# A change to a kernel

A Trainium2 kernel in Tile. Each change is traced through the code before it is run; then its result is given, and at the end why.

## The inputs

From the reference program:

~~~python
D_MODEL = 1024
BATCH = 1
SEQ = 512
DEPTH = 1
CHUNK = 64
N_PREV_CHUNKS = 8
HEAD_DIM = 64
N_HEADS_A = 8
REL_CLIP = 128
N_HEADS_B = 8
N_KV_B = 2
N_IDX_HEADS = 8
IDX_DIM = 64
TOPK_MAX = 256
Q_BLOCK = 128
ROPE_THETA = 500000.0
ROT_DIM = HEAD_DIM // 4
D_FF = 2816
EPS = 1e-6
WIDTH_A = N_HEADS_A * HEAD_DIM
WIDTH_B = N_HEADS_B * HEAD_DIM
WIDTH_KV_B = N_KV_B * HEAD_DIM
SPLIT_SIZES = (WIDTH_A, WIDTH_A, WIDTH_A,
               WIDTH_B, WIDTH_KV_B, WIDTH_KV_B,
               N_IDX_HEADS * IDX_DIM, IDX_DIM,
               N_IDX_HEADS,
               D_MODEL, D_MODEL)
D_IN = sum(SPLIT_SIZES)
N_MIXERS = 2
SB_HEADS = 16
SB_HEAD_DIM = D_MODEL // SB_HEADS
LRU_WIDTH = D_MODEL
LRU_BLOCKS = 16
LRU_BLOCK_W = LRU_WIDTH // LRU_BLOCKS
LRU_C = 8.0
CONV_W = 4
NORM_EPS = 1e-6
_drawn_inputs = setup_inputs
def setup_inputs(seed=0):
    out = dict(first_inputs(seed))
    for name, value in second_inputs(seed + 1).items():
        if name != "x":
            out[name + "_2"] = value
    return out
def setup_inputs(seed=0):
    import zlib
    import numpy as np
    out = dict(_drawn_inputs(seed))
    spreads = {}
    factors = {'n1_g': 4.362,
     'n2_g': 4.548,
     'rel_bias': 4.402,
     'n3_g': 6.512,
     'l0_ff1_norm_2': 6.249,
     'l0_mix_norm_2': 4.459,
     'l0_sb_q_norm_2': 8.0,
     'l0_sb_k_norm_2': 8.0,
     'l0_ff2_norm_2': 8.0}
    for name, (base, spread) in spreads.items():
        noise = np.random.default_rng([zlib.crc32(name.encode()), seed]).standard_normal(out[name].shape)
        drawn = base * np.exp(spread * noise) if base else spread * noise
        out[name] = __import__('jax').numpy.asarray(drawn.astype(out[name].dtype))
    for name, factor in factors.items():
        out[name] = (out[name] * factor).astype(out[name].dtype)
    return out
~~~

## The kernel

This version passes the check below.

~~~python
from contextlib import ExitStack
import numpy as np
import concourse.bass as bass
import concourse.tile as tile
from concourse import mybir
from concourse._compat import with_exitstack
F32 = mybir.dt.float32
F32R = mybir.dt.float32r
AF = mybir.ActivationFunctionType
OP = mybir.AluOpType
PSUM = bass.MemoryType.PSUM
P = 128
S = 512
D = 1024
KD = 8
DFF = 2816
NF = 22
EPS = 1e-6
NEG = -1e30
TAKEN = -3e38
T_QI, T_KI, T_QA, T_KA, T_QB, T_KB, T_GA, T_GB = 0, 4, 5, 9, 13, 17, 18, 26
N_T = 34
VCOLS = 648
VH = 324
G_N1, G_N2, G_N3, G_NF, G_F1, G_MX, G_F2 = range(7)
class Flow:
    def __init__(self):
        self.t = 0
        self.due = []
        self.dense = None
    def at(self, delay, fn):
        self.due.append((self.t + delay, fn))
    def fire(self):
        while True:
            now = [d for d in self.due if d[0] <= self.t]
            if not now:
                return
            self.due = [d for d in self.due if d[0] > self.t]
            for _, fn in now:
                fn()
    def pull(self, n):
        for _ in range(n):
            got = 0 if self.dense is None else next(self.dense, 0)
            self.t += 1
            self.fire()
            if got == 0:
                self.dense = None
            if got != 1:
                return False
        return True
    def settle(self):
        while self.due:
            self.t += 1
            self.fire()
@with_exitstack
def block_kernel(ctx: ExitStack, tc: tile.TileContext, a, out):
    nc = tc.nc
    dve, act, pe, pool = nc.vector, nc.scalar, nc.tensor, nc.gpsimd
    consts = ctx.enter_context(tc.tile_pool(name="consts", bufs=1))
    wpool = ctx.enter_context(tc.tile_pool(name="wpool", bufs=3))
    slots = ctx.enter_context(tc.tile_pool(name="slots", bufs=NSLOT))
    small = ctx.enter_context(tc.tile_pool(name="small", bufs=12))
    psum = ctx.enter_context(tc.tile_pool(name="psum", bufs=8, space=PSUM))
    if MANUAL is not None:
        ctx.enter_context(tc.manual_schedule(**MANUAL))
    def sl(dt=F32):
        return slots.tile([P, S], dt, name="sl", tag="sl")
    def bank():
        return psum.tile([P, S], F32, name="ps", tag="ps")
    plan = []
    for n in range(2 * NF):
        plan.append((a["f1_in"][n], 1024))
    def out_chunks(w):
        for m in range(KD):
            for k0, nk in ((0, 8), (8, 8), (16, 6)):
                plan.append((w[m][:, k0 * P:(k0 + nk) * P], nk * P))
    def v_chunks(w, half):
        for c0, nk in ((0, 3), (3, 3), (6, 2)):
            plan.append((w[half][:, c0 * VH:(c0 + nk) * VH], nk * VH))
    def sv_chunks(half):
        for c in range(4):
            plan.append((a["sb_v"][half][:, c * 1024:(c + 1) * 1024], 1024))
    out_chunks(a["f1_out"])
    v_chunks(a["mix_v"], 0)
    for n in MIX_HEAD:
        plan.append((a["mix_t"][n], 1024))
    v_chunks(a["mix_v"], 1)
    for n in MIX_BODY:
        plan.append((a["mix_t"][n], 1024))
    for m in range(KD):
        plan.append((a["br"][m][:, :512], 512))
    for m in range(KD):
        plan.append((a["br"][m][:, 512:], 512))
    for m in range(KD):
        plan.append((a["w_out"][m], 1024))
    for n in range(2 * NF):
        plan.append((a["f2_in"][n], 1024))
    out_chunks(a["f2_out"])
    for n in range(2 * NF):
        plan.append((a["f3_in"][n], 1024))
    out_chunks(a["f3_out"])
    for kind, n in SB_ORDER:
        if kind == "v":
            sv_chunks(n)
        else:
            plan.append((a["sb_qk"][n], 1024))
            plan.append((a["sb_qk"][8 + n], 1024))
    for m in range(KD):
        plan.append((a["sb_o"][m], 1024))
    for n in range(2 * NF):
        plan.append((a["f4_in"][n], 1024))
    out_chunks(a["f4_out"])
    raws, ready, taken = [], [], [0]
    def load_ahead(most=SPLIT_AHEAD + RAW_BUFS):
        while len(raws) < len(plan) and len(raws) < taken[0] + most:
            src, n = plan[len(raws)]
            raw = wpool.tile([P, 1024], F32, name="wraw", tag="wraw", bufs=RAW_BUFS)
            nc.sync.dma_start(raw[:, :n], src)
            raws.append(raw)
    def split_ahead(most=SPLIT_AHEAD):
        while len(ready) < len(plan) and len(ready) < taken[0] + most:
            c = len(ready)
            raw, n = raws[c], plan[c][1]
            wh = wpool.tile([P, 1024], F32R, name="wh", tag="wh", bufs=SPLIT_AHEAD + 1)
            wl = wpool.tile([P, 1024], F32R, name="wl", tag="wl", bufs=SPLIT_AHEAD + 1)
            act.activation(wh[:, :n], raw[:, :n], AF.Copy)
            dve.tensor_tensor(wl[:, :n], raw[:, :n], wh[:, :n].bitcast(F32), op=OP.subtract)
            ready.append((wh, wl))
            raws[c] = None
            load_ahead()
    def weight(src, n):
        c = taken[0]
        assert str(plan[c][0]) == str(src) and plan[c][1] == n, (c, plan[c], src)
        got = ready[c]
        ready[c] = None
        taken[0] = c + 1
        load_ahead()
        return got
    def split(x):
        h = sl(F32R)
        l = sl(F32R)
        act.activation(h, x, AF.Copy)
        dve.tensor_tensor(l, x, h.bitcast(F32), op=OP.subtract)
        return h, l
    def mm3(ps, wh, wl, xh, xl, start, stop):
        pe.matmul(ps, wh, xh, start=start, stop=False)
        pe.matmul(ps, wh, xl, start=False, stop=False)
        pe.matmul(ps, wl, xh, start=False, stop=stop)
    x = [consts.tile([P, S], F32, name=f"x{k}") for k in range(KD)]
    gains = consts.tile([P, 58], F32, name="gains")
    nc.scalar.dma_start(gains, a["gains"])
    load_ahead(1)
    for k in range(KD):
        nc.sync.dma_start(x[k], a["x"][k])
    load_ahead()
    cmat = consts.tile([P, 4 * P], F32, name="cmat")
    nc.scalar.dma_start(cmat, a["cmat"])
    ones = cmat[:, 0:P]
    ident = cmat[:, P:2 * P]
    later = cmat[:, 2 * P:3 * P]
    halves = cmat[:, 3 * P:4 * P]
    act.preload_act_table_set("natural_log_exp_and_others")
    def gain(n, k):
        return gains[:, n * 8 + k:n * 8 + k + 1]
    epst = consts.tile([P, 1], F32, name="epst")
    dve.memset(epst, EPS)
    def rsqrt(out_t, ps, scale):
        y = sl()
        act.activation(y, ps, AF.Ln, scale=scale, bias=epst)
        act.activation(y, y, AF.Exp, scale=-0.5)
        t = sl()
        dve.scalar_tensor_tensor(t, y, -0.5 * scale, y, op0=OP.mult, op1=OP.mult)
        dve.scalar_tensor_tensor(t, ps, EPS / scale, t, op0=OP.add, op1=OP.mult)
        dve.scalar_tensor_tensor(out_t, t, 1.5, y, op0=OP.add, op1=OP.mult)
    class Norm:
        def __init__(self):
            self.acc = None
        def add(self, t, scale=1.0):
            if self.acc is None:
                self.acc = sl()
                act.activation(self.acc, t, AF.Square, scale=scale)
            else:
                sq = sl()
                act.activation(sq, t, AF.Square, scale=scale)
                dve.tensor_tensor(self.acc, self.acc, sq, op=OP.add)
        def total(self):
            ps = bank()
            pe.matmul(ps, ones, self.acc, start=True, stop=True)
            return ps
        def rstd(self):
            ps = self.total()
            act.preload_act_table_set("natural_log_exp_and_others")
            r = sl()
            rsqrt(r, ps, 1.0 / D)
            return r
    def scaled_split(t, g):
        h = sl(F32R)
        l = sl(F32R)
        act.activation(h, t, AF.Copy, scale=g)
        dve.scalar_tensor_tensor(l, t, g, h.bitcast(F32), op0=OP.mult, op1=OP.subtract)
        return h, l
    def proj(ps, src, n, xs, k0=0, total=KD):
        wh, wl = weight(src, n)
        nk = n // P
        for k in range(nk):
            c = slice(k * P, (k + 1) * P)
            mm3(ps, wh[:, c], wl[:, c], xs[k0 + k][0], xs[k0 + k][1], k0 + k == 0, k0 + k == total - 1)
            if k == nk - 1:
                split_ahead()
            yield 1
    def run(g):
        for _ in g:
            pass
    def ffn(xs, rstd, w_in, w_out, done, lag=2, at=0):
        hid = []
        rs = None
        wait = []
        def finish(pg, pu):
            g = sl()
            dve.tensor_tensor(g, pg, rs, op=OP.mult)
            act.activation(g, g, AF.Silu)
            dve.tensor_tensor(g, pu, g, op=OP.mult)
            hid.append(split(g))
        for f in range(NF):
            pg, pu = bank(), bank()
            run(proj(pg, w_in[2 * f], 1024, xs))
            run(proj(pu, w_in[2 * f + 1], 1024, xs))
            wait.append((pg, pu))
            if f == at:
                rs = rstd()
            if f + 1 >= lag:
                for w in wait:
                    finish(*w)
                wait = []
        for m in range(KD):
            ps = bank()
            for k0, nk in ((0, 8), (8, 8), (16, 6)):
                run(proj(ps, w_out[m][:, k0 * P:(k0 + nk) * P], nk * P, hid, k0, NF))
            t = sl()
            dve.scalar_tensor_tensor(t, ps, 0.5, rs, op0=OP.mult, op1=OP.mult)
            dve.tensor_tensor(x[m], x[m], t, op=OP.add)
            done(m)
    norm = Norm()
    xs = []
    split_ahead(1)
    for k in range(KD):
        xs.append(scaled_split(x[k], gain(G_N1, k)))
    split_ahead()
    for k in range(KD):
        norm.add(x[k])
    later_r = consts.tile([P, P], F32R, name="later_r")
    dve.tensor_copy(later_r, later)
    ones_r = consts.tile([P, P], F32R, name="ones_r")
    dve.tensor_copy(ones_r, ones)
    cc = consts.tile([P, KD], F32, name="cc")
    dve.tensor_tensor(cc, gains[:, G_NF * 8:G_NF * 8 + 8], gains[:, G_F1 * 8:G_F1 * 8 + 8], op=OP.mult)
    qg = consts.tile([P, 1], F32, name="qg")
    dve.tensor_scalar(qg, gains[:, 56:57], 0.125, None, op0=OP.mult)
    adm = consts.tile([P, P], F32, name="adm")
    pool.memset(adm, 0.0)
    pool.memset(adm[0:64, 64:128], NEG)
    nrm2 = Norm()
    hs = []
    def done1(m):
        nrm2.add(x[m])
        hs.append(scaled_split(x[m], gain(G_N2, m)))
    ffn(xs, norm.rstd, a["f1_in"], a["f1_out"], done1, lag=3, at=1)
    F = Flow()
    cs = [sl(), sl()]
    nc.scalar.dma_start(cs[0], a["rope"][0])
    nc.scalar.dma_start(cs[1], a["rope"][1])
    turned = [sl(), sl(), sl()]
    for t in turned:
        pool.memset(t, 0.0)
    def column_of(r, out_c):
        pt = bank()
        for b in range(4):
            pe.transpose(pt[:, b * P:(b + 1) * P], r[:, b * P:(b + 1) * P], ident)
        for b in range(4):
            dve.tensor_copy(out_c[:, b:b + 1], pt[:, b * P:b * P + 1])
    rcol = consts.tile([P, 4], F32, name="rcol")
    state = {}
    T = {}
    def evac(ps, scale=1.0):
        t = sl()
        if scale == 1.0:
            dve.tensor_tensor(t, ps, state["r"], op=OP.mult)
        else:
            dve.scalar_tensor_tensor(t, ps, scale, state["r"], op0=OP.mult, op1=OP.mult)
        return t
    def rope(t, n):
        r = turned.pop(0)
        turned.append(r)
        for b in (0, 64):
            nc.scalar.dma_start(r[b:b + 8, :], t[b + 8:b + 16, :])
            nc.scalar.dma_start(r[b + 8:b + 16, :], t[b:b + 8, :])
        def finish():
            u = sl()
            dve.tensor_tensor(u, r, cs[1], op=OP.mult)
            dve.tensor_tensor(t, t, cs[0], op=OP.mult)
            dve.tensor_tensor(t, t, u, op=OP.add)
            F.at(STACK_LAG, stack)
        def stack():
            if n == T_KI:
                T[n] = split(t)
            elif n == T_KB:
                T[n] = stack_k(t, LOW), stack_k(t, HIGH)
            else:
                T[n] = stack_q(t, LOW), stack_q(t, HIGH)
        F.at(ROPE_LAG, finish)
    def t_tile(n):
        ps = bank()
        yield from proj(ps, a["mix_t"][n], 1024, hs)
        def finish():
            scale = 0.125 if n < T_KI or T_QA <= n < T_KA or T_QB <= n < T_KB else 1.0
            t = evac(ps, scale)
            if n <= T_KI or T_QB <= n <= T_KB:
                F.at(2, lambda: rope(t, n))
            elif T_QA <= n < T_QB:
                F.at(2, lambda: stack_a(t, n))
            else:
                T[n] = t
        F.at(1, finish)
    def stack_a(t, n):
        f = stack_q if n < T_KA else stack_k
        T[n] = f(t, LOW), f(t, HIGH)
    vab = [sl() for _ in range(4)]
    vb = consts.tile([P, 4, 136], F32, name="vb")
    wsc = consts.tile([P, 4, 8], F32, name="wsc")
    def v_tile(half):
        pv = [bank() for _ in range(4)]
        for c0, nk in ((0, 3), (3, 3), (6, 2)):
            wh, wl = weight(a["mix_v"][half][:, c0 * VH:(c0 + nk) * VH], nk * VH)
            for b in range(4):
                for k in range(nk):
                    kk = c0 + k
                    hh, hl = hs[kk][0][:, b * P:(b + 1) * P], hs[kk][1][:, b * P:(b + 1) * P]
                    c = slice(k * VH, (k + 1) * VH)
                    pe.matmul(pv[b][:, :VH], hh, wh[:, c], start=kk == 0, stop=False)
                    pe.matmul(pv[b][:, :VH], hh, wl[:, c], start=False, stop=False)
                    pe.matmul(pv[b][:, :VH], hl, wh[:, c], start=False, stop=kk == KD - 1)
                if b == 3:
                    split_ahead()
                yield 1
        def finish():
            for b in range(4):
                r = rcol[:, b:b + 1]
                if half == 0:
                    dve.tensor_scalar(vb[:, b, :], pv[b][:, :136], r, None, op0=OP.mult)
                    dve.tensor_scalar(vab[b][:, :VH - 136], pv[b][:, 136:VH], r, None, op0=OP.mult)
                else:
                    dve.tensor_scalar(vab[b][:, VH - 136:], pv[b][:, :VH], r, None, op0=OP.mult)
            if half == 0:
                dve.tensor_scalar(wsc, vb[:, :, 128:136], 8.0 ** -0.5, None, op0=OP.mult)
        if half == 0:
            state["r"] = nrm2.rstd()
            F.at(6, lambda: column_of(state["r"], rcol))
            F.at(7, finish)
        else:
            F.at(1, finish)
    def head_dense():
        yield from v_tile(0)
        for n in MIX_HEAD:
            yield from t_tile(n)
    ga = {}
    oa, ob = [None] * 4, [None] * 4
    def body_dense():
        yield from v_tile(1)
        for n in MIX_BODY:
            yield from t_tile(n)
        for m in range(KD):
            ps = bank()
            yield from proj(ps, a["br"][m][:, :512], 512, oa, 0, 4)
            def finish(ps=ps, m=m):
                t = sl()
                act.copy(t, ps)
                ga[m] = t
            F.at(1, finish)
    bmask = [adm, None, None, None]
    def scores():
        rl = {}
        items = [(i, h) for i in (3, 2, 1) for h in range(8)]
        def add(i, h, t):
            n = (i + 1) * P
            dve.scalar_tensor_tensor(bmask[i][:, :n], t[:, :n], wsc[:, i, h:h + 1], bmask[i][:, :n],
                                     op0=OP.mult, op1=OP.add)
        prev = None
        for i, h in items:
            n = (i + 1) * P
            if h == 0:
                bmask[i] = sl()
                pool.memset(bmask[i][:, :n], 0.0)
                pool.memset(bmask[i][0:64, n - 64:n], NEG)
            ps = bank()
            mm_pair(ps, T[T_QI + h // 2][h % 2], T[T_KI], i)
            t = sl()
            act.activation(t[:, :n], ps[:, :n], AF.Relu)
            if prev is not None:
                add(*prev)
            prev = (i, h, t)
            yield 1
        add(*prev)
        yield 1
    def topk():
        for i in (1, 2, 3):
            n = (i + 1) * P
            sc = bmask[i]
            for _ in range(16):
                m8 = small.tile([P, 8], F32, name="m8")
                dve.max(m8, sc[:, :n])
                yield 1
                dve.match_replace(sc[:, :n], m8, sc[:, :n], TAKEN)
                yield 1
            dve.tensor_scalar(sc[:, :n], sc[:, :n], 0.5 * TAKEN, NEG, op0=OP.is_gt, op1=OP.mult)
            yield 1
    def attention(items):
        live = {}
        def front(t, g):
            score, add, v_of, i, emit = items[t]
            n = (i + 1) * P
            ps = bank()
            score(ps, i, g)
            s = sl()
            mx = small.tile([P, 1], F32, name="mx")
            sm = small.tile([P, 1], F32, name="sm")
            dve.tensor_tensor_reduce(s[:, :n], ps[:, :n], add(i, g), -1.0, 3e38, OP.add, OP.min, mx)
            act.activation(s[:, :n], s[:, :n], AF.Exp, bias=mx, scale=-1.0, accum_out=sm)
            live[t, g] = (s, sm)
        def norm_(t, g):
            s, sm = live[t, g]
            n = (items[t][3] + 1) * P
            dve.reciprocal(sm, sm)
            act.activation(s[:, :n], s[:, :n], AF.Copy, scale=sm)
        def turn(t, g):
            s, _ = live[t, g]
            i = items[t][3]
            pt = bank()
            for j in range(i + 1):
                pe.transpose(pt[:, j * P:(j + 1) * P], s[:, j * P:(j + 1) * P], ident)
            st = sl()
            act.copy(st[:, :(i + 1) * P], pt[:, :(i + 1) * P])
            live[t, g] = st
        def back(ts):
            po = bank()
            for b, t in enumerate(ts):
                _, _, v_of, i, _ = items[t]
                for j in range(i + 1):
                    for g, hr in enumerate((LOW, HIGH)):
                        pe.matmul(po[hr, b * P:(b + 1) * P], v_of(j)[:, hr], live[t, g][:, j * P:(j + 1) * P],
                                  start=j == 0, stop=j == i)
            for b, t in enumerate(ts):
                items[t][4](po[:, b * P:(b + 1) * P], items[t][3])
                del live[t, 0], live[t, 1]
        nt = len(items)
        for t in range(nt + BACK + 1):
            for g in range(2):
                if t < nt:
                    front(t, g)
                if TURN <= t < nt + TURN:
                    turn(t - TURN, g)
                if g and t >= BACK and (t - BACK) % 2:
                    back((t - BACK - 1, t - BACK))
                for _ in range(TOPK_STEP):
                    next(tk, 0)
                yield 1
                if t < nt:
                    norm_(t, g)
    def emitter(store, n):
        box = {"n": 0}
        def emit(po, i):
            if not box["n"]:
                box["o"] = sl()
            act.copy(box["o"][:, i * P:(i + 1) * P], po)
            box["n"] += 1
            if box["n"] == 4:
                store[n] = split(box["o"])
        return emit
    LOW, HIGH = slice(0, 64), slice(64, 128)
    def stack_q(t, hr):
        q = sl(F32R)
        lo = HIGH if hr is LOW else LOW
        act.activation(q[hr], t[hr], AF.Copy)
        dve.tensor_tensor(q[lo], t[hr], q[hr].bitcast(F32), op=OP.subtract)
        return q
    def stack_k(t, hr):
        kh, kl = sl(F32R), sl(F32R)
        lo = HIGH if hr is LOW else LOW
        act.activation(kh[hr], t[hr], AF.Copy)
        dve.tensor_tensor(kl[hr], t[hr], kh[hr].bitcast(F32), op=OP.subtract)
        act.activation(kh[lo], t[hr], AF.Copy)
        dve.tensor_tensor(kl[lo], t[hr], kh[hr].bitcast(F32), op=OP.subtract)
        return kh, kl
    def mm_pair(ps, q, k, i):
        n = max((i + 1) * P, 256)
        for x_, part in enumerate(k):
            pe.matmul(ps[:, :n], q[:, i * P:(i + 1) * P], part[:, :n], start=x_ == 0, stop=x_ == 1)
    bias = {}
    def bias_of(h):
        bias[h] = sl()
        nc.gpsimd.dma_start(bias[h], a["bias"][h])
        pool.memset(bias[h][0:64, S - 64:S], NEG)
    items_a, items_b = [], []
    for n in range(4):
        ea, eb = emitter(oa, n), emitter(ob, n)
        def add_a(i, g, n=n):
            h = 2 * n + g
            if i == 0 and h + 2 < 8:
                bias_of(h + 2)
            return bias[h][:, S - (i + 1) * P:]
        for i in range(4):
            items_a.append((lambda ps, i, g, n=n: mm_pair(ps, T[T_QA + n][g], T[T_KA + n][g], i), add_a,
                            lambda j, n=n: vab[j][:, n * P:(n + 1) * P], i, ea))
            items_b.append((lambda ps, i, g, n=n: mm_pair(ps, T[T_QB + n][g], T[T_KB][g], i),
                            lambda i, g: bmask[i][:, :(i + 1) * P], lambda j: vb[:, j, 0:128], i, eb))
    items_b.sort(key=lambda item: item[3])
    F.dense = head_dense()
    while F.pull(1):
        pass
    F.dense = body_dense()
    bias_of(0)
    bias_of(1)
    credit = 0.0
    def weave(side, rate):
        nonlocal credit
        for _ in side:
            credit += rate
            k = int(credit)
            credit -= k
            F.pull(k)
    while T_QI + 3 not in T:
        F.pull(1)
    weave(scores(), RATE_SC)
    while T_KA not in T:
        F.pull(1)
    F.pull(2)
    tk = topk()
    weave(attention(items_a + items_b), RATE_AB)
    while F.pull(1):
        pass
    F.settle()
    mg = []
    def gates(m):
        if m < KD:
            for t in (T[T_GB + m], T[T_GA + m]):
                act.activation(t, t, AF.Sigmoid)
    gates(0)
    gates(1)
    for m in range(KD):
        pb = bank()
        run(proj(pb, a["br"][m][:, 512:], 512, ob, 0, 4))
        gates(m + 2)
        sa, sb = T.pop(T_GA + m), T.pop(T_GB + m)
        pool.tensor_tensor(sa, ga[m], sa, op=OP.mult)
        dve.tensor_tensor(sb, pb, sb, op=OP.mult)
        dve.tensor_tensor(sa, sa, sb, op=OP.add)
        mg.append(split(sa))
    norm = Norm()
    xs = []
    for m in range(KD):
        ps = bank()
        run(proj(ps, a["w_out"][m], 1024, mg))
        dve.tensor_tensor(x[m], ps, x[m], op=OP.add)
        norm.add(x[m])
        xs.append(scaled_split(x[m], gain(G_N3, m)))
    nf, nf1 = Norm(), Norm()
    ys = []
    def done2(m):
        nf.add(x[m])
        nf1.add(x[m], gain(G_NF, m))
        ys.append(scaled_split(x[m], cc[:, m:m + 1]))
    ffn(xs, norm.rstd, a["f2_in"], a["f2_out"], done2)
    def rstd_pair():
        r = nf.rstd()
        ps = nf1.total()
        m1 = sl()
        dve.tensor_tensor(m1, ps, r, op=OP.mult)
        dve.tensor_tensor(m1, m1, r, op=OP.mult)
        r2 = sl()
        rsqrt(r2, m1, 1.0 / D)
        dve.tensor_tensor(r2, r2, r, op=OP.mult)
        state["nf"] = r
        return r2
    nx = Norm()
    zs = []
    def done3(m):
        nx.add(x[m])
        zs.append(scaled_split(x[m], gain(G_MX, m)))
    def ffn3_norm():
        r2 = rstd_pair()
        for m in range(KD):
            dve.scalar_tensor_tensor(x[m], x[m], gain(G_NF, m), state["nf"], op0=OP.mult, op1=OP.mult)
        return r2
    ffn(ys, ffn3_norm, a["f3_in"], a["f3_out"], done3)
    F = Flow()
    v = [[None, None] for _ in range(4)]
    rcol2 = consts.tile([P, 4], F32, name="rcol2")
    Q, K = {}, {}
    def sv_tile(half):
        pv = [bank() for _ in range(4)]
        for c in range(4):
            wh, wl = weight(a["sb_v"][half][:, c * 1024:(c + 1) * 1024], 1024)
            for b in range(4):
                for k in range(2):
                    kk = c * 2 + k
                    hh, hl = zs[kk][0][:, b * P:(b + 1) * P], zs[kk][1][:, b * P:(b + 1) * P]
                    cl = slice(k * S, (k + 1) * S)
                    pe.matmul(pv[b], hh, wh[:, cl], start=kk == 0, stop=False)
                    pe.matmul(pv[b], hh, wl[:, cl], start=False, stop=False)
                    pe.matmul(pv[b], hl, wh[:, cl], start=False, stop=kk == KD - 1)
                    if b == 3 and k == 1:
                        split_ahead()
                    yield 1
        def finish():
            for b in range(4):
                v[b][half] = sl()
                dve.tensor_scalar(v[b][half], pv[b], rcol2[:, b:b + 1], None, op0=OP.mult)
        F.at(1, finish)
    def qk_tile(n, which, g):
        ps = bank()
        yield from proj(ps, a["sb_qk"][n], 1024, zs)
        if "r2" not in state:
            state["r2"] = nx.rstd()
            F.at(7, lambda: column_of(state["r2"], rcol2))
        def first():
            t = sl()
            dve.tensor_tensor(t, ps, state["r2"], op=OP.mult)
            sq = sl()
            act.activation(sq, t, AF.Square)
            F.at(NORM_LAG, lambda: second(t, sq))
        def second(t, sq):
            pm = bank()
            pe.matmul(pm, halves, sq, start=True, stop=True)
            rs = sl()
            rsqrt(rs, pm, 1.0 / 64)
            dve.scalar_tensor_tensor(t, t, g, rs, op0=OP.mult, op1=OP.mult)
            which[n % 8] = t
        F.at(1, first)
    def sb_dense():
        for kind, n in SB_ORDER:
            if kind == "v":
                yield from sv_tile(n)
            else:
                yield from qk_tile(n, Q, qg)
                yield from qk_tile(8 + n, K, gains[:, 57:58])
        for m in range(EARLY):
            early.append((bank(), weight(a["sb_o"][m], 1024)))
            if m == 0:
                split_ahead()
        for k in range(7):
            while os_[k] is None:
                yield 2
            for ps, (wh, wl) in early:
                c = slice(k * P, (k + 1) * P)
                mm3(ps, wh[:, c], wl[:, c], *os_[k], k == 0, False)
                yield 1
    early = []
    COLS = {0: (0, 0), 1: (1, 0), 3: (1, 384), 2: (2, 0)}
    os_ = [None] * KD
    HALF = (slice(0, 64), slice(64, 128))
    def stick():
        live = {}
        def front(n, bs):
            f = live.setdefault(n, {"lb": [{}, {}], "ls": [{}, {}], "sh": [{}, {}], "sl": [{}, {}]})
            q, k = Q[n], K[n]
            for b in bs:
                pz = [bank(), bank()]
                for sb in range(4):
                    if COLS[sb][0] != b:
                        continue
                    c, w = COLS[sb][1], S - sb * P
                    for g, hr in enumerate(HALF):
                        pe.matmul(pz[g][:, c:c + w], k[hr, sb * P:(sb + 1) * P], q[hr, sb * P:], start=True, stop=True)
                for g in range(2):
                    soft(f, g, b, pz[g])
            for b in bs:
                w = (S, 384, 256)[b]
                for g in range(2):
                    hh, ll = sl(F32R), sl(F32R)
                    ls = f["ls"][g][b]
                    act.activation(hh[:, :w], ls[:, :w], AF.Copy)
                    dve.tensor_tensor(ll[:, :w], ls[:, :w], hh[:, :w].bitcast(F32), op=OP.subtract)
                    f["sh"][g][b], f["sl"][g][b] = hh, ll
        def soft(f, g, b, pz):
            w = 256 if b == 2 else S
            l = sl()
            act.activation(l[:, :w], pz[:, :w], AF.Abs)
            act.activation(l[:, :w], l[:, :w], AF.Exp, scale=-1.0)
            act.activation(l[:, :w], l[:, :w], AF.Ln, bias=1.0)
            t = sl()
            dve.scalar_tensor_tensor(t[:, :w], pz[:, :w], 0.0, l[:, :w], op0=OP.min, op1=OP.subtract)
            dve.scalar_tensor_tensor(l[:, :w], pz[:, :w], 0.0, l[:, :w], op0=OP.max, op1=OP.add)
            diagonal(l, b)
            f["lb"][g][b], f["ls"][g][b] = t, l
        def diagonal(l, b):
            for sb in range(4):
                if COLS[sb][0] == b:
                    d = l[:, COLS[sb][1]:COLS[sb][1] + P]
                    pool.affine_select(d, d, pattern=[[1, P]], compare_op=OP.is_gt, fill=0.0,
                                       base=0, channel_multiplier=-1)
        def middle(n, g):
            f = live[n]
            sp, parts, lb = f["ls"][g], (f["sh"][g], f["sl"][g]), f["lb"][g]
            pc = [bank() for _ in range(3)]
            for sb in (0, 1, 3, 2):
                b, c = COLS[sb]
                for j in range(sb, 4):
                    bj, cj = COLS[j]
                    w = S - j * P
                    dst = pc[b][:, c + (j - sb) * P:c + (j - sb) * P + w]
                    if w == P:
                        pe.matmul(dst, later if j == sb else ones, sp[bj][:, cj:cj + w], start=j == sb, stop=True)
                        continue
                    m = later_r if j == sb else ones_r
                    for x_, part in enumerate(parts):
                        pe.matmul(dst, m, part[bj][:, cj:cj + w], start=j == sb and x_ == 0, stop=False)
            for b in range(3):
                w = 256 if b == 2 else S
                dve.tensor_tensor(lb[b][:, :w], lb[b][:, :w], pc[b][:, :w], op=OP.subtract)
                act.activation(lb[b][:, :w], lb[b][:, :w], AF.Exp)
                diagonal(lb[b], b)
        def back(n):
            lb = live.pop(n)["lb"]
            po = bank()
            for sb in range(4):
                b, c = COLS[sb]
                w = S - sb * P
                for g, hr in enumerate(HALF):
                    cv = (n % 4) * P + g * 64
                    pe.matmul(po[hr, sb * P:], v[sb][n // 4][:, cv:cv + 64], lb[g][b][:, c:c + w],
                              start=sb == 0, stop=sb == 3)
            pair = split(po)
            F.at(4, lambda: os_.__setitem__(n, pair))
        for n in range(KD + 1):
            if n < KD:
                while min(n + 1, 7) not in K and F.pull(1):
                    pass
                while n not in K:
                    F.t += 1
                    F.fire()
                front(n, (1, 2))
            yield 1
            if n:
                middle(n - 1, 0)
            yield 1
            if n < KD:
                front(n, (0,))
            yield 1
            if n:
                middle(n - 1, 1)
            yield 1
            yield 1
            if n:
                while v[0][(n - 1) // 4] is None and F.pull(1):
                    pass
                back(n - 1)
            yield 1
    F.dense = sb_dense()
    while 0 not in K:
        F.pull(1)
    credit = 0.0
    weave(stick(), RATE_SB)
    while F.pull(1):
        pass
    F.settle()
    norm = Norm()
    xs = []
    for m in range(KD):
        if m < EARLY:
            ps, (wh, wl) = early[m]
            c = slice(7 * P, 8 * P)
            mm3(ps, wh[:, c], wl[:, c], *os_[7], False, True)
            split_ahead()
        else:
            ps = bank()
            run(proj(ps, a["sb_o"][m], 1024, os_))
        dve.tensor_tensor(x[m], ps, x[m], op=OP.add)
        norm.add(x[m])
        xs.append(scaled_split(x[m], gain(G_F2, m)))
    def done4(m):
        nc.sync.dma_start(out[m], x[m])
    ffn(xs, norm.rstd, a["f4_in"], a["f4_out"], done4)
NSLOT = 66
RAW_BUFS = 2
SPLIT_AHEAD = 4
MANUAL = dict(engines={mybir.EngineType.PE, mybir.EngineType.Activation, mybir.EngineType.SP})
RATE_SC = 1.0
RATE_AB = 3.2
TOPK_STEP = 2
TURN = 2
ROPE_LAG = 10
STACK_LAG = 5
BACK = 3
RATE_SB = 3.3
NORM_LAG = 11
EARLY = 4
MIX_HEAD = [T_KI, 0, 1, 2, 3]
MIX_BODY = [T_QA, T_KA, T_QA + 1, T_KA + 1, T_QA + 2, T_KA + 2, T_QA + 3, T_KA + 3, T_QB, T_QB + 1, T_QB + 2,
            T_QB + 3, T_KB] + list(range(T_GA, T_GA + 16))
SB_ORDER = [("q", 0), ("v", 0), ("q", 1), ("q", 2), ("q", 3), ("q", 4), ("q", 5), ("v", 1), ("q", 6), ("q", 7)]
def _tiles(w, order=None):
    kk, n = w.shape
    t = w.reshape(kk // P, P, n // P, P).transpose(2, 1, 0, 3).reshape(n // P, P, kk)
    return np.ascontiguousarray(t if order is None else t[order])
def _cols(w, half):
    n = w.shape[1]
    return np.ascontiguousarray(w.reshape(KD, P, n // half, half).transpose(2, 1, 0, 3).reshape(n // half, P, KD * half))
def _rope_consts():
    inv = np.power(np.float32(500000.0), -np.arange(0, 16, 2, dtype=np.float32) / np.float32(16))
    ang = np.arange(S, dtype=np.float32)[None, :] * inv.astype(np.float32)[:, None]
    c = np.ones((P, S), np.float32)
    s = np.zeros((P, S), np.float32)
    for b in (0, 64):
        c[b:b + 16] = np.concatenate([np.cos(ang)] * 2)
        s[b:b + 16] = np.concatenate([-np.sin(ang), np.sin(ang)])
    return np.stack([c, s]).astype(np.float32)
def _const_mats():
    i = np.arange(P)
    ones = np.ones((P, P), np.float32)
    ident = np.eye(P, dtype=np.float32)
    later = (i[:, None] > i[None, :]).astype(np.float32)
    halves = (i[:, None] // 64 == i[None, :] // 64).astype(np.float32)
    return np.concatenate([ones, ident, later, halves], axis=1)
def _layout(inp):
    g = lambda n: np.asarray(inp[n])
    r = {}
    r["x"] = np.ascontiguousarray(g("x")[0].T.reshape(KD, P, S))
    cols = [g("n1_g")[0], g("n2_g")[0], g("n3_g")[0], g("nf_g"), g("l0_ff1_norm_2"), g("l0_mix_norm_2"),
            g("l0_ff2_norm_2")]
    cols = [c.reshape(KD, P).T for c in cols]
    cols += [np.concatenate([g(n)] * 2)[:, None] for n in ("l0_sb_q_norm_2", "l0_sb_k_norm_2")]
    r["gains"] = np.ascontiguousarray(np.concatenate(cols, axis=1))
    r["cmat"] = _const_mats()
    r["rope"] = _rope_consts()
    pair = np.stack([np.arange(NF), NF + np.arange(NF)], axis=1).ravel()
    for n, wi, wo in (("f1", g("ffn1_w_in")[0], g("ffn1_w_out")[0]), ("f2", g("ffn2_w_in")[0], g("ffn2_w_out")[0]),
                      ("f3", g("l0_ff1_w_in_2"), g("l0_ff1_w_out_2")), ("f4", g("l0_ff2_w_in_2"), g("l0_ff2_w_out_2"))):
        r[n + "_in"] = _tiles(wi, pair)
        r[n + "_out"] = _tiles(wo)
    w = g("w_in")[0]
    ofs = np.cumsum([0, 512, 512, 512, 512, 128, 128, 512, 64, 8, 1024, 1024])
    qa, ka, va, qb, kb, vb, qi, ki, wi, ga, gb = (np.arange(ofs[i], ofs[i + 1]) for i in range(11))
    perm = np.concatenate([np.concatenate([np.arange(h * 64, h * 64 + 64), np.arange((h + 4) * 64, (h + 5) * 64)])
                           for h in range(4)])
    r["mix_t"] = _tiles(w[:, np.concatenate([qi, ki, ki, qa, ka, qb[perm], kb, ga, gb])])
    r["mix_v"] = _cols(w[:, np.concatenate([vb, wi, va])], VH)
    q = np.arange(P)[:, None]
    c = np.arange(S)[None, :]
    r["bias"] = np.ascontiguousarray(g("rel_bias")[0][:, np.clip(384 + q - c, -128, 128) + 128])
    br = [_tiles(g("w_branch_a")[0]), _tiles(g("w_branch_b")[0][perm])]
    r["br"] = np.ascontiguousarray(np.concatenate(br, axis=2))
    r["w_out"] = _tiles(g("w_out")[0])
    wq = g("l0_sb_w_qkv_2")
    r["sb_qk"] = _tiles(wq[:, :2048])
    r["sb_v"] = _cols(wq[:, 2048:], S)
    r["sb_o"] = _tiles(g("l0_sb_w_o_2"))
    return r
def kernel(**inputs):
    import concourse.bacc as bacc
    from concourse.bass_utils import run_bass_kernel_spmd as run
    arrays = _layout(inputs)
    nc = bacc.Bacc("TRN2", target_bir_lowering=False, num_devices=1)
    aps = {n: nc.dram_tensor(f"in_{n}_dram", v.shape, mybir.dt.from_np(v.dtype), kind="ExternalInput").ap()
           for n, v in arrays.items()}
    out = nc.dram_tensor("out_0_dram", (KD, P, S), F32, kind="ExternalOutput").ap()
    with tile.TileContext(nc) as tc:
        block_kernel(tc, aps, out)
    r = run(nc, [{f"in_{n}_dram": v for n, v in arrays.items()}], core_ids=[0])
    o = r.results[0]["out_0_dram"].reshape(D, S)
    return np.ascontiguousarray(o.T).reshape(1, S, D)
~~~

## The check

Each version is built for the chip and then run in the instruction-level simulator with its race detector on. The run must end, and the outputs must be finite and agree with the reference within bounds. A version can fail by a data race, a semaphore race, a deadlock, NaN or inf, wrong values, a read of memory that it has not written, or a refusal by the build. The simulator fills memory that was never written with NaN and refuses most reads of bytes that still belong to an earlier tile. Tile gives a tile its slot at its first write; tiles of one tag take their slots in the order in which the code first writes them, while other ready work may be reordered; a deadlock over slots is found when the kernel is built. The race detector takes semaphore waits and drains, with what follows from them, as order. Queue order serves between TensorE's matmuls and transposes, except in the row-tile case below; on another engine it does not order a compute instruction's write after an earlier compute instruction's read, whatever the distance. It also counts as data races, when nothing orders them, two engines on one PSUM bank and 32-partition quadrant, reads included; two matmuls from different row tiles of one tiling mode into one bank and quadrant; and two Pool instructions in which different Q7 cores both read or both write the same 16 partitions, the cores being counted from each operand's start partition. A wait on an engine's compute instruction covers its earlier compute instructions. Most reads of SBUF or PSUM bytes last written under another tensor's name are refused, padding included.

## Change 1, to the kernel above

~~~diff
--- before.py
+++ after.py
@@ -77,9 +77,9 @@
     def v_chunks(w, half):
         for c0, nk in ((0, 3), (3, 3), (6, 2)):
             plan.append((w[half][:, c0 * VH:(c0 + nk) * VH], nk * VH))
-    def sv_chunks(half):
-        for c in range(4):
-            plan.append((a["sb_v"][half][:, c * 1024:(c + 1) * 1024], 1024))
+    def sv_chunks(quarter):
+        for c in range(2):
+            plan.append((a["sb_v"][quarter][:, c * 1024:(c + 1) * 1024], 1024))
     out_chunks(a["f1_out"])
     v_chunks(a["mix_v"], 0)
     for n in MIX_HEAD:
@@ -248,10 +248,6 @@
     split_ahead()
     for k in range(KD):
         norm.add(x[k])
-    later_r = consts.tile([P, P], F32R, name="later_r")
-    dve.tensor_copy(later_r, later)
-    ones_r = consts.tile([P, P], F32R, name="ones_r")
-    dve.tensor_copy(ones_r, ones)
     cc = consts.tile([P, KD], F32, name="cc")
     dve.tensor_tensor(cc, gains[:, G_NF * 8:G_NF * 8 + 8], gains[:, G_F1 * 8:G_F1 * 8 + 8], op=OP.mult)
     qg = consts.tile([P, 1], F32, name="qg")
@@ -592,28 +588,33 @@
         return r2
     ffn(ys, ffn3_norm, a["f3_in"], a["f3_out"], done3)
     F = Flow()
-    v = [[None, None] for _ in range(4)]
+    v = [[None] * 4 for _ in range(2)]
     rcol2 = consts.tile([P, 4], F32, name="rcol2")
     Q, K = {}, {}
-    def sv_tile(half):
-        pv = [bank() for _ in range(4)]
-        for c in range(4):
-            wh, wl = weight(a["sb_v"][half][:, c * 1024:(c + 1) * 1024], 1024)
-            for b in range(4):
-                for k in range(2):
-                    kk = c * 2 + k
+    def sv_tile(quarter):
+        pv = [bank() for _ in range(2)]
+        for c in range(2):
+            wh, wl = weight(a["sb_v"][quarter][:, c * 1024:(c + 1) * 1024], 1024)
+            for k in range(4):
+                kk = c * 4 + k
+                cl = slice(k * 256, (k + 1) * 256)
+                for b in range(4):
                     hh, hl = zs[kk][0][:, b * P:(b + 1) * P], zs[kk][1][:, b * P:(b + 1) * P]
-                    cl = slice(k * S, (k + 1) * S)
-                    pe.matmul(pv[b], hh, wh[:, cl], start=kk == 0, stop=False)
-                    pe.matmul(pv[b], hh, wl[:, cl], start=False, stop=False)
-                    pe.matmul(pv[b], hl, wh[:, cl], start=False, stop=kk == KD - 1)
-                    if b == 3 and k == 1:
+                    dst = pv[b // 2][:, (b % 2) * 256:(b % 2 + 1) * 256]
+                    pe.matmul(dst, hh, wh[:, cl], start=kk == 0 and b % 2 == 0, stop=False)
+                    pe.matmul(dst, hh, wl[:, cl], start=False, stop=False)
+                    pe.matmul(dst, hl, wh[:, cl], start=False, stop=kk == KD - 1 and b % 2 == 1)
+                    if b == 3 and k == 3:
                         split_ahead()
-                    yield 1
+                    if b % 2:
+                        yield 1
         def finish():
-            for b in range(4):
-                v[b][half] = sl()
-                dve.tensor_scalar(v[b][half], pv[b], rcol2[:, b:b + 1], None, op0=OP.mult)
+            for c in range(2):
+                t = sl()
+                for b in range(2):
+                    cl = slice(b * 256, (b + 1) * 256)
+                    dve.tensor_scalar(t[:, cl], pv[c][:, cl], rcol2[:, 2 * c + b:2 * c + b + 1], None, op0=OP.mult)
+                v[c][quarter] = t
         F.at(1, finish)
     def qk_tile(n, which, g):
         ps = bank()
@@ -642,130 +643,142 @@
             else:
                 yield from qk_tile(n, Q, qg)
                 yield from qk_tile(8 + n, K, gains[:, 57:58])
-        for m in range(EARLY):
-            early.append((bank(), weight(a["sb_o"][m], 1024)))
-            if m == 0:
-                split_ahead()
-        for k in range(7):
-            while os_[k] is None:
-                yield 2
-            for ps, (wh, wl) in early:
-                c = slice(k * P, (k + 1) * P)
-                mm3(ps, wh[:, c], wl[:, c], *os_[k], k == 0, False)
-                yield 1
+        for ms in EARLY:
+            for m in ms:
+                early.append((bank(), weight(a["sb_o"][m], 1024)))
+            split_ahead(SPLIT_AHEAD + 1 - len(early))
+            for k in range(7):
+                while os_[k] is None:
+                    yield 2
+                for m in ms:
+                    ps, (wh, wl) = early[m]
+                    c = slice(k * P, (k + 1) * P)
+                    mm3(ps, wh[:, c], wl[:, c], *os_[k], k == 0, False)
+                    yield 1
     early = []
-    COLS = {0: (0, 0), 1: (1, 0), 3: (1, 384), 2: (2, 0)}
     os_ = [None] * KD
+    A0, A1, Z2, B1, B0 = range(5)
+    AT = ({0: (A0, 0), 1: (A1, 0), 2: (Z2, 0), 3: (A1, 384)}, {0: (B0, 0), 1: (B1, 0), 2: (Z2, 256), 3: (B1, 384)})
+    nlater = consts.tile([P, P], F32, name="nlater")
+    dve.scalar_tensor_tensor(nlater, later, -1.0, ident, op0=OP.mult, op1=OP.subtract)
+    nones = consts.tile([P, P], F32, name="nones")
+    dve.tensor_scalar(nones, ones, -1.0, None, op0=OP.mult)
+    nlater_r = consts.tile([P, P], F32R, name="nlater_r")
+    dve.tensor_copy(nlater_r, nlater)
+    nones_r = consts.tile([P, P], F32R, name="nones_r")
+    dve.tensor_copy(nones_r, nones)
     HALF = (slice(0, 64), slice(64, 128))
     def stick():
-        live = {}
-        def front(n, bs):
-            f = live.setdefault(n, {"lb": [{}, {}], "ls": [{}, {}], "sh": [{}, {}], "sl": [{}, {}]})
+        def front(n):
             q, k = Q[n], K[n]
-            for b in bs:
-                pz = [bank(), bank()]
+            z = [bank() for _ in range(5)]
+            started = set()
+            for pair in (((0, 1), (1, 1)), ((0, 3), (1, 2)), ((0, 0), (1, 0)), ((0, 2), (1, 3))):
+                for g, sb in pair:
+                    b, c = AT[g][sb]
+                    pe.matmul(z[b][:, c:c + S - sb * P], k[HALF[g], sb * P:(sb + 1) * P], q[HALF[g], sb * P:],
+                              start=b not in started, stop=True, skip_group_check=True)
+                    started.add(b)
+            return z
+        def diagonal(t, b):
+            for g in range(2):
                 for sb in range(4):
-                    if COLS[sb][0] != b:
+                    if AT[g][sb][0] == b:
+                        d = t[:, AT[g][sb][1]:AT[g][sb][1] + P]
+                        pool.affine_select(d, d, pattern=[[1, P]], compare_op=OP.is_gt, fill=0.0,
+                                           base=0, channel_multiplier=-1)
+        def soft(z):
+            def one(b):
+                t = sl()
+                act.activation(t, z[b], AF.Abs)
+                act.activation(t, t, AF.Exp, scale=-1.0)
+                act.activation(t, t, AF.Ln, bias=1.0)
+                dve.scalar_tensor_tensor(t, z[b], 0.0, t, op0=OP.max, op1=OP.add)
+                diagonal(t, b)
+                return t
+            return one
+        def middle(z, sp, hl, g):
+            for j in (3, 1, 0, 2):
+                bj, cj = AT[g][j]
+                w = S - j * P
+                for sb in range(j, -1, -1):
+                    b, c = AT[g][sb]
+                    dst = z[b][:, c + (j - sb) * P:c + (j - sb) * P + w]
+                    if w == P:
+                        pe.matmul(dst, nlater if j == sb else nones, sp[bj][:, cj:cj + w], start=False, stop=True,
+                                  skip_group_check=True)
                         continue
-                    c, w = COLS[sb][1], S - sb * P
-                    for g, hr in enumerate(HALF):
-                        pe.matmul(pz[g][:, c:c + w], k[hr, sb * P:(sb + 1) * P], q[hr, sb * P:], start=True, stop=True)
-                for g in range(2):
-                    soft(f, g, b, pz[g])
-            for b in bs:
-                w = (S, 384, 256)[b]
-                for g in range(2):
-                    hh, ll = sl(F32R), sl(F32R)
-                    ls = f["ls"][g][b]
-                    act.activation(hh[:, :w], ls[:, :w], AF.Copy)
-                    dve.tensor_tensor(ll[:, :w], ls[:, :w], hh[:, :w].bitcast(F32), op=OP.subtract)
-                    f["sh"][g][b], f["sl"][g][b] = hh, ll
-        def soft(f, g, b, pz):
-            w = 256 if b == 2 else S
-            l = sl()
-            act.activation(l[:, :w], pz[:, :w], AF.Abs)
-            act.activation(l[:, :w], l[:, :w], AF.Exp, scale=-1.0)
-            act.activation(l[:, :w], l[:, :w], AF.Ln, bias=1.0)
-            t = sl()
-            dve.scalar_tensor_tensor(t[:, :w], pz[:, :w], 0.0, l[:, :w], op0=OP.min, op1=OP.subtract)
-            dve.scalar_tensor_tensor(l[:, :w], pz[:, :w], 0.0, l[:, :w], op0=OP.max, op1=OP.add)
-            diagonal(l, b)
-            f["lb"][g][b], f["ls"][g][b] = t, l
-        def diagonal(l, b):
-            for sb in range(4):
-                if COLS[sb][0] == b:
-                    d = l[:, COLS[sb][1]:COLS[sb][1] + P]
-                    pool.affine_select(d, d, pattern=[[1, P]], compare_op=OP.is_gt, fill=0.0,
-                                       base=0, channel_multiplier=-1)
-        def middle(n, g):
-            f = live[n]
-            sp, parts, lb = f["ls"][g], (f["sh"][g], f["sl"][g]), f["lb"][g]
-            pc = [bank() for _ in range(3)]
-            for sb in (0, 1, 3, 2):
-                b, c = COLS[sb]
-                for j in range(sb, 4):
-                    bj, cj = COLS[j]
-                    w = S - j * P
-                    dst = pc[b][:, c + (j - sb) * P:c + (j - sb) * P + w]
-                    if w == P:
-                        pe.matmul(dst, later if j == sb else ones, sp[bj][:, cj:cj + w], start=j == sb, stop=True)
-                        continue
-                    m = later_r if j == sb else ones_r
-                    for x_, part in enumerate(parts):
-                        pe.matmul(dst, m, part[bj][:, cj:cj + w], start=j == sb and x_ == 0, stop=False)
-            for b in range(3):
-                w = 256 if b == 2 else S
-                dve.tensor_tensor(lb[b][:, :w], lb[b][:, :w], pc[b][:, :w], op=OP.subtract)
-                act.activation(lb[b][:, :w], lb[b][:, :w], AF.Exp)
-                diagonal(lb[b], b)
-        def back(n):
-            lb = live.pop(n)["lb"]
+                    hi, lo = hl[bj]
+                    m = nlater_r if j == sb else nones_r
+                    pe.matmul(dst, m, hi[:, cj:cj + w], start=False, stop=True, skip_group_check=True)
+                    pe.matmul(dst, m, lo[:, cj:cj + w], start=False, stop=True, skip_group_check=True)
+        def weights(z, t, b):
+            act.activation(t[b], z[b], AF.Exp)
+            diagonal(t[b], b)
+        def back(n, t):
             po = bank()
             for sb in range(4):
-                b, c = COLS[sb]
-                w = S - sb * P
-                for g, hr in enumerate(HALF):
-                    cv = (n % 4) * P + g * 64
-                    pe.matmul(po[hr, sb * P:], v[sb][n // 4][:, cv:cv + 64], lb[g][b][:, c:c + w],
+                for g in range(2):
+                    b, c = AT[g][sb]
+                    cv = (sb % 2) * 256 + (n % 2) * P + g * 64
+                    pe.matmul(po[HALF[g], sb * P:], v[sb // 2][n // 2][:, cv:cv + 64], t[b][:, c:c + S - sb * P],
                               start=sb == 0, stop=sb == 3)
             pair = split(po)
-            F.at(4, lambda: os_.__setitem__(n, pair))
-        for n in range(KD + 1):
-            if n < KD:
-                while min(n + 1, 7) not in K and F.pull(1):
+            F.at(3, lambda: os_.__setitem__(n, pair))
+        last = None
+        for n in range(KD):
+            while n not in K and F.pull(1):
+                pass
+            while n not in K:
+                F.t += 1
+                F.fire()
+            z = front(n)
+            one = soft(z)
+            sp, hl = {}, {}
+            sp[A1] = one(A1)
+            yield 2
+            sp[A0] = one(A0)
+            yield 2
+            hl[A1] = split(sp[A1])
+            sp[Z2] = one(Z2)
+            yield 2
+            hl[A0] = split(sp[A0])
+            sp[B1] = one(B1)
+            yield 2
+            hl[Z2] = split(sp[Z2])
+            sp[B0] = one(B0)
+            yield 2
+            if n:
+                while v[1][(n - 1) // 2] is None and F.pull(1):
                     pass
-                while n not in K:
-                    F.t += 1
-                    F.fire()
-                front(n, (1, 2))
+                back(n - 1, last)
+            yield 2
+            hl[B1] = split(sp[B1])
+            yield 2
+            hl[B0] = split(sp[B0])
+            yield 2
+            middle(z, sp, hl, 0)
+            weights(z, sp, A1)
+            weights(z, sp, A0)
             yield 1
-            if n:
-                middle(n - 1, 0)
-            yield 1
-            if n < KD:
-                front(n, (0,))
-            yield 1
-            if n:
-                middle(n - 1, 1)
-            yield 1
-            yield 1
-            if n:
-                while v[0][(n - 1) // 4] is None and F.pull(1):
-                    pass
-                back(n - 1)
-            yield 1
+            middle(z, sp, hl, 1)
+            for b in (Z2, B1, B0):
+                weights(z, sp, b)
+            yield 5
+            last = sp
+        yield 7
+        back(KD - 1, last)
     F.dense = sb_dense()
-    while 0 not in K:
-        F.pull(1)
-    credit = 0.0
-    weave(stick(), RATE_SB)
+    for steps in stick():
+        F.pull(steps)
     while F.pull(1):
         pass
     F.settle()
     norm = Norm()
-    xs = []
-    for m in range(KD):
-        if m < EARLY:
+    xs = [None] * KD
+    ne = len(early)
+    for m in [ne] + list(range(ne)) + list(range(ne + 1, KD)):
+        if m < ne:
             ps, (wh, wl) = early[m]
             c = slice(7 * P, 8 * P)
             mm3(ps, wh[:, c], wl[:, c], *os_[7], False, True)
@@ -775,7 +788,7 @@
             run(proj(ps, a["sb_o"][m], 1024, os_))
         dve.tensor_tensor(x[m], ps, x[m], op=OP.add)
         norm.add(x[m])
-        xs.append(scaled_split(x[m], gain(G_F2, m)))
+        xs[m] = scaled_split(x[m], gain(G_F2, m))
     def done4(m):
         nc.sync.dma_start(out[m], x[m])
     ffn(xs, norm.rstd, a["f4_in"], a["f4_out"], done4)
@@ -790,13 +803,13 @@
 ROPE_LAG = 10
 STACK_LAG = 5
 BACK = 3
-RATE_SB = 3.3
 NORM_LAG = 11
-EARLY = 4
+EARLY = ((0, 1), (2,))
 MIX_HEAD = [T_KI, 0, 1, 2, 3]
 MIX_BODY = [T_QA, T_KA, T_QA + 1, T_KA + 1, T_QA + 2, T_KA + 2, T_QA + 3, T_KA + 3, T_QB, T_QB + 1, T_QB + 2,
             T_QB + 3, T_KB] + list(range(T_GA, T_GA + 16))
-SB_ORDER = [("q", 0), ("v", 0), ("q", 1), ("q", 2), ("q", 3), ("q", 4), ("q", 5), ("v", 1), ("q", 6), ("q", 7)]
+SB_ORDER = [("q", 0), ("v", 0), ("q", 1), ("q", 2), ("q", 3), ("v", 1), ("q", 4), ("q", 5), ("v", 2), ("q", 6),
+            ("q", 7), ("v", 3)]
 def _tiles(w, order=None):
     kk, n = w.shape
     t = w.reshape(kk // P, P, n // P, P).transpose(2, 1, 0, 3).reshape(n // P, P, kk)
@@ -851,7 +864,7 @@
     r["w_out"] = _tiles(g("w_out")[0])
     wq = g("l0_sb_w_qkv_2")
     r["sb_qk"] = _tiles(wq[:, :2048])
-    r["sb_v"] = _cols(wq[:, 2048:], S)
+    r["sb_v"] = _cols(wq[:, 2048:], 256)
     r["sb_o"] = _tiles(g("l0_sb_w_o_2"))
     return r
 def kernel(**inputs):
~~~

### Trace

1. Hunks in order.
- `sv_chunks`, `SB_ORDER`, `_cols(..., 256)`: V weights become four quarters of shape [128, 8·256], two 1024-wide chunks each.
- `later_r`/`ones_r` removed; `nlater`, `nones` and their F32R copies added later (consts, small growth).
- `sv_tile`: two banks, two 256-column groups per bank; `v[c][quarter]`.
- `sb_dense`: three early banks, new `split_ahead` argument; tags `ps`, `wh`, `wl`.
- `front`: five banks `z`, matmuls from row halves 0–63 and 64–127, `Z2` written by both halves.
- `soft`, `middle`, `weights`, `back`: the suffix sums accumulate onto `z`; Exp is written into `sp`.
- New driving loop, final loop order `[ne, 0..ne-1, ne+1..]`.

2. V layout and plan. `_cols(w, 256)` gives quarter q as [P, KD·256]; chunk c holds k = 4c..4c+3, and `cl = k*256` picks kk = 4c+k. `sv_chunks` appends the same slices in `SB_ORDER` order, so the assert in `weight` holds. In `back`, head pair n has V columns 128n, which is quarter n//2 at offset (n%2)·128; token block sb sits in `v[sb//2]` at (sb%2)·256. `cv` matches.

3. `sv_tile` accumulation. b=0, kk=0 has start on `pv[0][:, 0:256]` and clears the bits of the whole bank. b=1, kk=0 writes columns 256:512 without start, finds clear bits and overwrites. Later trips add. The Trainium skill, PSUM — Partial Sum Buffer, names this idiom as working when the columns are disjoint, which they are. `finish` uses `rcol2[:, 2c+b]`, token block 2c+b. `rcol2` is scheduled 7 ticks after the end of Q0; K0 takes 8 ticks and V0 16 more before `finish`, so it is written first.

4. Arithmetic. `nlater = -later - ident` is −1 for partition ≥ column, so the diagonal block subtracts softplus over s' ≥ s. Since log sigmoid(z) = z − softplus(z), `z` plus these sums equals the old `lb − pc`. Widths: j=0 512, j=1 384, j=2 256, j=3 128 in fp32. `dst` for j=3, sb=0 is `A0[:, 384:512]`; for j=2, sb=1 it is `A1[:, 128:384]`. The values are right. `front` covers every column of all five banks: A1 0:384 and 384:512, Z2 0:256 and 256:512, B1 likewise. So `one(b)` reads full banks that are written and whose bits are set.

5. Order of the `front` matmuls, one trip:
1. g0 sb1 → A1[0:384], start
2. g1 sb1 → B1[0:384], start
3. g0 sb3 → A1[384:512]
4. g1 sb2 → Z2[256:512], start
5. g0 sb0 → A0, start
6. g1 sb0 → B0, start
7. g0 sb2 → Z2[0:256], no start
8. g1 sb3 → B1[384:512]

Matmul 4 reads `k[64:128]` and `q[64:128]`; matmul 7 reads `k[0:64]` and `q[0:64]`. The Trainium skill, TensorE: Matmul & The Clock Gate, states that the row tile follows the operands' start partition. Both have K=64 and M=128, so they are different row tiles of one tiling mode, and both write all four quadrants of bank `z[Z2]`.

6. Does anything order 4 before 7? They are three places apart in the queue, but the check does not accept queue order across row tiles. Matmuls 5 and 6 may carry waits for bank release. Those banks were last read by ScalarE or VectorE, so such waits do not cover matmul 4. No reader of Z2 lies between them, because `one(Z2)` comes after `front` returns. The columns are disjoint, and two TensorE instructions on one tile get queue order only. The Trainium skill, PSUM — Partial Sum Buffer, says different row tiles may not access one bank at once and that software must synchronise them. The old code gave each half its own tile, `pz = [bank(), bank()]`, indexed `pz[g]`; that separation is removed. No printed line supplies a semaphore or drain. This is a bank conflict on trip n=0.

7. Other PE pairs. A1 takes 1 and 3, both g0; B1 takes 2 and 8, both g1, so the row tile is the same. `middle` uses K=128 and follows ScalarE and VectorE results computed from `z`, which waited on `front`. `back` splits by output partitions 0–63 and 64–127, which are different quadrants. In `one`, ScalarE Abs reads `z[b]` before VectorE does, chained through `t`. `weights(z, sp, A1)` writes `sp[A1]` after `middle(…, 0)`, and `middle(…, 1)` reads only B1, Z2 and B0. Z2's Exp comes after both `middle` calls, so no softplus is overwritten early.

8. PSUM slots, 8 banks. `z` holds five from `front` to `weights`, leaving three. Ticks: Q0 ends at 8 and K0 at 16; K0's `first` fires at 17 and `second` at 28, so trip 0 starts at tick 28, with V0's two banks held until tick 33. That makes seven. Q1 takes the eighth at 33 as V0's are released. Each trip pulls 16+1+5 = 22 ticks. The peak is a `pm` plus a V pair plus `po`: 5+3 = 8. `po` and `pm` are freed by readers issued directly after them.

9. Early banks. Dense work totals 16·8+4·16 = 192 ticks. K1 is ready at 60, K2 at 76, K3 at 92, K4 at 136, K5 at 152, K6 at 184, K7 at 200. Trips start at 28, 60, 82, 104, 136, 158, 184, 206. At tick 193, in trip 6, the two early banks are first written while V3's pair is freed by `finish` at the same tick; `os_[0]` is already set. `back(5)` at tick 194 finds `v[1][2]` set and takes `po`, giving 5+2+1 = 8. K7's `pm` follows after `po` is split. In trip 7 the dense generator stalls on `os_[6]` with `yield 2`, and each stall ends the pull. `os_[6]` is set three ticks after `back(6)`. The third early bank is then written near the end of trip 7, when `po` is free: 5+3 = 8. `back(7)` needs a ninth, and `z` is released by `weights`, issued earlier. No cycle appears, though there is no margin.

10. Weight slots, `bufs = 5`. After early 0 and 1, `split_ahead(3)` fills up to taken+3; two held plus three ahead is 5. After the third, `split_ahead(2)` adds nothing: three held plus two. In the final loop m=3 runs `proj`, and `split_ahead()` writes chunks 5, 6 and 7 (chunk 4 is already ready). Chunk 5 takes chunk 3's slot. Chunk 6 needs the slot of an early chunk, freed by the last `mm3` of `early[0]` on TensorE, which needs `os_[7]`. Its split was issued before on ScalarE, and its bank is already held. Chunk 7 waits likewise on `early[1]`. Those matmuls do not wait on ScalarE work behind the stalled copy, so this resolves.

11. Legality. `nlater` and `nones` are written by VectorE from SBUF before use. The F32R matmuls have widths of 256 or more and write all 128 partitions. What `skip_group_check` disables is not printed; the verdict does not rest on it.

12. Weighing. Layout, flags and arithmetic close, and the slot counts are tight but show no cycle. The remaining fault is matmuls 4 and 7 of `front`, from row tiles 64 and 0 into bank `z[Z2]`, with no printed wait between them. It occurs on every trip and every schedule, and the check counts it as a data race. A slot deadlock or refusal at build is possible but not shown by the trace. The forecast is a data race.

Verdict before the run: it fails with a data race (chance of passing: 30 in 100).

### Result

The version failed with a data race.

~~~text
PsumBankConflict: PSUM bank conflict (core 0): PE WRITE(ps_11256) and the earlier PE WRITE(ps_11256) both use PSUM bank 1, partitions 0-31, and nothing orders them: the earlier instruction is PE instruction #6780 and engine PE is only synchronized with PE instructions through #6776. PSUM collision: two Tensor Engine matmuls from different row tiles (stationary operands at SBUF partitions 64 and 0, tiling mode 64x128) write the same PSUM bank quadrant (partitions 0-127 and 0-127) without ordering. The PE array runs different row tiles of one tiling mode concurrently; on trn2 this is NRT error 1004 (PSUM_COLLISION) at 4 or more fp32 columns per matmul and silently wrong sums at 1-2 columns.
Prior Instruction I-11262 :  PE Matmult out=[dt.float32@ps_11256_set+256:[[512, 128], [1, 256]]] in=[dt.float32@sl_11108_set+33024:[[512, 64], [1, 256]], dt.float32@sl_11156_set+33024:[[512, 64], [1, 128]]] start_tensor_calc=True stop_tensor_calc=True tile_size=(64, 128) tile_position=(64, 0) 
Current Instruction I-11265 :  PE Matmult out=[dt.float32@ps_11256_set:[[512, 128], [1, 256]]] in=[dt.float32@sl_11108_set+256:[[512, 64], [1, 256]], dt.float32@sl_11156_set+256:[[512, 64], [1, 128]]] start_tensor_calc=False stop_tensor_calc=True tile_size=(64, 128) tile_position=(0, 0)  update:S[PE_49]+=2
~~~

## Trying a fix

Steps 5 and 6 of the trace found this fault. I-11262 is matmul 4, `g1 sb2` from row 64 into columns 256:512; I-11265 is matmul 7, `g0 sb2` from row 0 into columns 0:256, both of `ps_11256`, `z[Z2]`. PE is synchronized only through #6776, before #6780. Both need one row tile.

~~~diff
--- before.py
+++ after.py
@@ -673,9 +673,16 @@
             q, k = Q[n], K[n]
             z = [bank() for _ in range(5)]
+            for g in range(2):
+                dve.tensor_scalar(vb[:, 2 * (n % 2) + g, 0:P], k[:, 2 * P:3 * P], halves[:, g * 64:g * 64 + 1], None,
+                                  op0=OP.mult)
             started = set()
             for pair in (((0, 1), (1, 1)), ((0, 3), (1, 2)), ((0, 0), (1, 0)), ((0, 2), (1, 3))):
                 for g, sb in pair:
                     b, c = AT[g][sb]
-                    pe.matmul(z[b][:, c:c + S - sb * P], k[HALF[g], sb * P:(sb + 1) * P], q[HALF[g], sb * P:],
+                    if b == Z2:
+                        lhs, rhs = vb[:, 2 * (n % 2) + g, 0:P], q[:, sb * P:]
+                    else:
+                        lhs, rhs = k[HALF[g], sb * P:(sb + 1) * P], q[HALF[g], sb * P:]
+                    pe.matmul(z[b][:, c:c + S - sb * P], lhs, rhs,
                               start=b not in started, stop=True, skip_group_check=True)
                     started.add(b)
~~~

Both `Z2` writes now span 128 rows, so queue order serves. Columns 0 and 64 of `halves` zero the other head's rows, leaving each product unchanged. `vb` is dead after attention, so no bank, slot or SBUF space is added; two pairs of its blocks alternate between trips. `A1` and `B1` each keep one row tile. The remaining risk is a slot deadlock or another fault that the first one hid, since the bank counts have no margin. Chance of passing: 77 in 100.

The patched version produced NaN or inf.

~~~text
NonfiniteError: dt.float32@ps_11255_set:[[512, 128], [1, 512]]_acted has 1345 nonfinite elements, 2.05230712890625%
~~~

### A second try, on top of the first

The bank conflict is gone; a fault that it hid now shows. An activation with a `ps_11255` operand gives 1345 nonfinite elements out of 128 × 512. By its number this is likely `A1`, beside `Z2` at 11256, and its `Exp` in `weights`. For a key at or after its query, `diagonal` has zeroed `sp` in every row that `nlater` sums, so `z` stays raw. The `q` and `k` gains carry a factor of 8, so a score of q·k/8 can exceed 88, where fp32 `Exp` overflows. `diagonal` zeroes the result only afterwards. The removed `OP.min` bounded these elements by 0. The change set this off with `act.activation(t[b], z[b], AF.Exp)`. A bound at 0 before `Exp` is needed, placed in `weights` because it serves all five banks; unmasked logarithms are at most 0 anyway.

~~~diff
--- before.py
+++ after.py
@@ -721,5 +721,6 @@
                     pe.matmul(dst, m, lo[:, cj:cj + w], start=False, stop=True, skip_group_check=True)
         def weights(z, t, b):
-            act.activation(t[b], z[b], AF.Exp)
+            dve.tensor_scalar(t[b], z[b], 0.0, None, op0=OP.min)
+            act.activation(t[b], t[b], AF.Exp)
             diagonal(t[b], b)
         def back(n, t):
~~~

Every `Exp` input is now at most 0, so each weight is at most 1 before `diagonal` zeroes the masked part; valid weights change only where rounding left a positive logarithm. The write to `t[b]` follows the last matmul that reads it, as the old `Exp` did, and no tile is added. VectorE now frees each `z` bank, waiting only for TensorE, so no slot cycle is expected. A later race or a value mismatch could still be hidden. Chance of passing: 85 in 100.

The patched version passed the check.

The run confirms that no bank conflict or nonfinite value is left and that values agree; the patched version was not run on a chip. Both patches cure: `Z2` is written from one row tile, and every `Exp` input in `weights` is bounded at 0. Given up are the 64-row form of the two `Z2` matmuls and the direct `Exp` from PSUM, now behind a VectorE operation. That the nonfinite bank was `A1` is still only inferred.

## Why change 1 failed

Two rules decide the case. The page cited in step 6 gives the first: different row tiles of one tiling mode must not write one bank and quadrant unsynchronised, and disjoint columns do not help. The original kernel kept the halves in separate tiles, `pz[g]`.

The second is what the check refuses: elements that an activation computes and a mask will discard must be finite all the same when they are computed. By the printed code, `affine_select` with `fill=0.0` replaces them before `back` reads them, so their infinities would not reach the output. Against this second fault the patch satisfies the check and leaves the output the same but for rounding. The old code formed `min(z, 0)` minus a nonnegative term before `Exp`, masked elements included.

A chip is exposed to the first fault too: that page reports error 1004 from 4 fp32 columns up, and these two matmuls write 256 each. Whether the two overlap in time was not run.

The trace in hindsight. Steps 5 and 6 decided the first failure, naming the exact pair.

Step 4, "`z` plus these sums equals the old `lb − pc`", is false for masked elements: softplus is zeroed there, so raw `z` remains. "The values are right", and the arithmetic in step 12's "Layout, flags and arithmetic close", therefore hold only after the mask, not for the masked `Exp` results. The second fault was named by no step.

Step 8, "a `pm` plus a V pair plus `po`: 5+3 = 8", is false: 1+2+1 = 4, making 9.

Step 9, "K4 at 136, K5 at 152, K6 at 184, K7 at 200", is false: 124, 140, 172, 188. "136, 158, 184, 206" is false: trips 4–7 start at 126, 148, 172, 194. "`back(5)` at tick 194" is false: it is tick 182, when V3's pair is held and no early bank has been written yet. "At tick 193 … the two early banks are first written" holds for the first only; the second is written at tick 194.

The patched version passed, which settles the doubts about slot deadlock and refusal. Step 11 named the unprinted `skip_group_check` without resting on it.

To carry over. When a change packs several matmul outputs into one PSUM tile, list each writer's operand start partition and row count. Two 64-row matmuls of one tiling mode starting at partitions 0 and 64 that write the same bank and quadrant need one common row tile, separate tiles, or a real wait or an explicit drain, even with disjoint columns. When it also rewrites a formula ahead of a mask, work out the masked elements too: this check refuses an infinity from `Exp` even where a later select discards it.
